# A change to a kernel

A Trainium2 kernel in Tile for eight cores. Each change is traced through the code before it is run; then its result is given, and at the end why.

## The inputs

From the reference program:

~~~python
D_MODEL = 1024
BATCH = 1
SEQ = 1024
DEPTH = 2
GRID_W = 64
CTX_LEN = 256
N_MIXERS = 2
D_FF = 4 * D_MODEL
NORM_EPS = 1e-6
LRU_WIDTH = D_MODEL
LRU_HEADS = 4
LRU_BLOCK = LRU_WIDTH // LRU_HEADS
LRU_CONV = 4
LRU_CONV_LEFT = 2
LRU_C = 8.0
N_DIRS = 2
HYENA_ORDER = 2
HYENA_CONV = 3
HYENA_CONV_LEFT = 1
FILTER_BANDS = 16
FILTER_EMB = 1 + 2 * FILTER_BANDS
FILTER_HIDDEN = 64
FILTER_TARGET = 1e-2
FAST_DECAY_PCT = 0.3
SLOW_DECAY_PCT = 1.5
kernel_name = 'hybrid_rglru_hyena_diffusion_block'
~~~

The reference program's inputs, by name, type and shape, before any split over the cores:

~~~text
x: bfloat16 [1, 1024, 1024]
c: bfloat16 [1, 1024]
ctx: bfloat16 [1, 256, 1024]
c_ctx: bfloat16 [1024]
ada_w: bfloat16 [2, 1024, 6144]
ada_b: bfloat16 [2, 6144]
norm_g: bfloat16 [2, 2, 1024]
mlp_w1: bfloat16 [2, 1024, 4096]
mlp_w2: bfloat16 [2, 4096, 1024]
lru_w_in: bfloat16 [1, 1024, 2048]
lru_b_in: bfloat16 [1, 2048]
lru_conv_w: bfloat16 [1, 4, 1024]
lru_conv_b: bfloat16 [1, 1024]
lru_w_a: bfloat16 [1, 2, 4, 256, 256]
lru_b_a: bfloat16 [1, 2, 4, 256]
lru_w_i: bfloat16 [1, 2, 4, 256, 256]
lru_b_i: bfloat16 [1, 2, 4, 256]
lru_lambda: bfloat16 [1, 2, 1024]
lru_w_out: bfloat16 [1, 1024, 1024]
lru_b_out: bfloat16 [1, 1024]
hy_w_in: bfloat16 [1, 1024, 3072]
hy_b_in: bfloat16 [1, 3072]
hy_conv_w: bfloat16 [1, 3, 3072]
hy_conv_b: bfloat16 [1, 3072]
hy_fw1: bfloat16 [1, 33, 64]
hy_fb1: bfloat16 [1, 64]
hy_fw2: bfloat16 [1, 64, 64]
hy_fb2: bfloat16 [1, 64]
hy_fw3: bfloat16 [1, 64, 64]
hy_fb3: bfloat16 [1, 64]
hy_fw4: bfloat16 [1, 64, 4096]
hy_freq: bfloat16 [1, 64]
hy_skip: bfloat16 [1, 2, 1024]
hy_w_out: bfloat16 [1, 1024, 1024]
hy_b_out: bfloat16 [1, 1024]
final_g: bfloat16 [1024]
~~~

## The kernel

This version passes the check below. Parts that the changes do not touch are left out, as marked.

~~~python
import numpy as np
import ml_dtypes
from contextlib import ExitStack
import concourse.bass as bass
import concourse.tile as tile
from concourse import mybir
F32 = mybir.dt.float32
BF = mybir.dt.bfloat16
A = mybir.AluOpType
AF = mybir.ActivationFunctionType
GROUPS = [list(range(8))]
EPS = 1e-6
L = 1024
PI = np.pi
NP = 4
TP = 32
# ... lines 17 to 30 left out
def _tables():
    f = np.arange(512)
    om = PI * (2 * f + 1) / 2048.0
    tp = np.arange(512)
    fw = np.zeros((128, 2, 4, 2, 512), np.float64)
    iv = np.zeros((128, 4, 2, 2, 512), np.float64)
    for par in range(2):
        t = 2 * tp + par
        ang = np.outer(t, om)
        for cs, fn in enumerate((np.cos, np.sin)):
# ... lines 41 to 43 left out
    t = np.linspace(0.0, 1.0, L, dtype=np.float32)[:, None]
    w = (np.float32(2.0 * PI / L) * np.arange(L, dtype=np.float32))[:, None]
    bands = np.linspace(1e-4, 15, 16, dtype=np.float32)
    pos = np.concatenate([t, np.cos(bands * w), -np.sin(bands * w)], axis=-1).astype(np.float32)
    order = np.concatenate([np.arange(0, L, 2), np.arange(1, L, 2)])
    posT = np.ascontiguousarray(pos[order].T)
    tneg = np.ascontiguousarray((-t[order, 0]).reshape(8, 128).T)
    deltas = np.abs(np.linspace(np.log(1e-2) / 1.5, np.log(1e-2) / 0.3, 1024, dtype=np.float32))
    return (fw.astype(ml_dtypes.bfloat16), iv.astype(ml_dtypes.bfloat16), posT,
            tneg.astype(np.float32), deltas.astype(np.float32)[None, :])
def kernel(tc, ins, outs):
    nc = tc.nc
    V, S, G, T, SY = nc.vector, nc.scalar, nc.gpsimd, nc.tensor, nc.sync
    fw_np, iv_np, pos_np, tneg_np, del_np = _tables()
    c_fw = nc.inline_tensor(fw_np, name="c_fw")
    c_iv = nc.inline_tensor(iv_np, name="c_iv")
    c_pos = nc.inline_tensor(pos_np, name="c_pos")
# ... lines 61 to 67 stand in the diff
    oth = pid // 2 * 256 + 128 - half * 128
    def gated(dma, gate):
        tc.add_manual_dep(dma.ins, gate.ins.name,
                          mybir.DependencyInfo(mybir.DependencyClass.Sync, mybir.DependencyReason.DATA),
                          reason="bulk load behind an exchange")
    es = ExitStack()
    with es:
        P = es.enter_context(tc.sbuf_pool(name="persist", bufs=1))
        ps_pool = es.enter_context(tc.psum_pool(name="psp", bufs=6))
        acc_pool = es.enter_context(tc.psum_pool(name="accp", bufs=1))
        def ps(dt=F32, shape=(128, 512)):
            return ps_pool.tile(list(shape), dt, name="ps", tag="ps")
        def accs():
# ... lines 81 to 87 stand in the diff
        cols = P.tile([128, 128], F32, name="cols")
        cc_raw = P.tile([128, 2, 8], BF, name="cc_raw")
        cond = P.tile([128, 8, 2], BF, name="cond")
        epsc = P.tile([128, 1], F32, name="epsc")
        modc = P.tile([128, 3, 48], F32, name="modc")
        gs = P.tile([128, 5, 8], F32, name="gs")
        xT = P.tile([128, 8, 128], F32, name="xT")
        FW = P.tile([128, 2, 4, 2, 512], BF, name="FW")
        WP = es.enter_context(tc.sbuf_pool(name="wp", bufs=1))
        wo_t = WP.tile([128, 8, 1024], BF, name="wo", tag="wo")
# ... lines 98 to 104 stand in the diff
        st = ExitStack()
# ... lines 106 to 111 stand in the diff
        wi = ins["lru_w_in"][0, :, :].rearrange("(k p) c -> p k c", p=128)
        S.preload_act_table_set("natural_log_exp_and_others")
        S.dma_start(out=cc_raw[:, 0, :], in_=ins["c"][0, :].rearrange("(p k) -> p k", p=128))
        S.dma_start(out=cc_raw[:, 1, :], in_=ins["c_ctx"][:].rearrange("(p k) -> p k", p=128))
# ... lines 116 to 152 stand in the diff
        def warm(n, src=None):
            src = wsrc[:] if src is None else src
# ... lines 155 to 162 stand in the diff
        yp = LP.tile([128, 1024], BF, name="yp")
        ss = SP_.tile([128, 2], F32, name="ss")
        rstd = SP_.tile([128, 2], F32, name="rstd")
        S.activation(yp[0:32, :], co[:], AF.Square, accum_out=ss[0:32, 1:2])
        V.tensor_scalar(ec[:], cc_raw[:], -80.0, None, A.max)
        S.activation(ec[:], ec[:], AF.Exp, scale=-1.0)
        V.tensor_scalar(ec[:], ec[:], 1.0, None, A.add)
        V.reciprocal(ec[:], ec[:])
# ... lines 171 to 176 stand in the diff
        dgx = SP_.tile([128, 128], BF, name="dgx")
# ... lines 178 to 197 stand in the diff
                T.matmul(pt[:, k * 64:(k + 1) * 64], lhsT=xo[:, k * 128:(k + 1) * 128], rhs=dgx[:, j * 64:j * 64 + 64],
                         start=True, stop=True)
            if j == 0:
                V.tensor_copy(xs[j][:].rearrange("p k t -> p (k t)"), pt[:])
            else:
                S.activation(xs[j][:].rearrange("p k t -> p (k t)"), pt[:], AF.Copy)
        warm(3)
# ... lines 205 to 221 stand in the diff
            src = ins[nm][0, :, 0, :, :].rearrange("e r c -> r e c")
            SY.dma_start(out=wg[:, gi, :, 0, :], in_=src[bass.ds(half * 128, 128), :, :])
            SY.dma_start(out=wg[:, gi, :, 1, :], in_=src[bass.ds(128 - half * 128, 128), :, :])
        adaB = SP_.tile([128, 8, 1280], BF, name="adaB")
        SY.dma_start(out=adaB[:, :, 0:512], in_=aw[0][:, :, bass.ds(pid * 512 + 2048, 512)])
        for h in range(2):
            SY.dma_start(out=adaB[:, 4 * h:4 * h + 4, 512:1280], in_=aw[1][:, 4 * h:4 * h + 4, bass.ds(pid * 768, 768)])
        adabB = SP_.tile([1, 1280], BF, name="adabB")
        SY.dma_start(out=adabB[:, 0:512], in_=ins["ada_b"][0:1, bass.ds(pid * 512 + 2048, 512)])
        SY.dma_start(out=adabB[:, 512:1280], in_=ins["ada_b"][1:2, bass.ds(pid * 768, 768)])
        SY.dma_start(out=rowsB[0:8, :], in_=ins["lru_b_out"][0, :].rearrange("(t p) -> t p", p=128))
        SY.dma_start(out=rowsB[8:16, :], in_=ins["hy_b_out"][0, :].rearrange("(t p) -> t p", p=128))
        SY.dma_start(out=rowsB[16:24, :], in_=ins["final_g"][:].rearrange("(t p) -> t p", p=128))
        hcw = ins["hy_conv_w"][0, :, :].rearrange("k (g c) -> k g c", g=3)
        SY.dma_start(out=rowsB[24:33, :], in_=hcw[:, :, bass.ds(own, 128)])
        hcb = ins["hy_conv_b"][0, :].rearrange("(g c) -> g c", g=3)
        SY.dma_start(out=rowsB[33:36, :], in_=hcb[:, bass.ds(own, 128)])
        hbi = ins["hy_b_in"][0, :].rearrange("(g c) -> g c", g=3)
        SY.dma_start(out=rowsB[36:39, :], in_=hbi[:, bass.ds(own, 128)])
        for k in range(0, 8, 2):
            SY.dma_start(out=wo_t[:, k:k + 2, :], in_=wrows(ins["lru_w_out"][0, :, :])[:, k:k + 2, :])
        tneg = P.tile([128, 8], F32, name="tneg")
        SY.dma_start(out=tneg[:], in_=c_tneg[:, :])
        fw4 = P.tile([64, 4, 128], BF, name="fw4")
        SY.dma_start(out=fw4[:], in_=ins["hy_fw4"][0, :, :].rearrange("f (g c) -> f g c", g=4)[:, :, bass.ds(own, 128)])
        delb = P.tile([128, 128], F32, name="delb")
        SY.dma_start(out=delb[:], in_=c_del[0, bass.ds(own, 128)].partition_broadcast(128))
        skip_row = P.tile([1, 256], BF, name="skip_row")
        SY.dma_start(out=skip_row[:], in_=ins["hy_skip"][:, :, :].rearrange("a o c -> a (o c)"))
        convb_row = P.tile([1, 3, 128], BF, name="convb_row")
        SY.dma_start(out=convb_row[:], in_=hcb[:, bass.ds(own, 128)].unsqueeze(0))
        for h in range(2):
            SY.dma_start(out=w1_t[:, 4 * h:4 * h + 4, :], in_=wrows(ins["mlp_w1"][0, :, :])[:, 4 * h:4 * h + 4, :])
# ... lines 255 to 258 left out
            load_fw(par, kt)
        pt = ps(BF, (128, 1024))
        T.transpose(pt[:, 0:64], rowsA[:], idb[0:64, 0:64])
        V.tensor_copy(cols[:, 0:64], pt[:, 0:64])
        dgc = [[LP.tile([128, 128], BF, name=f"dgc{j}{k}") for k in range(4)] for j in range(2)]
        for j in range(2):
            for k in range(4):
                G.tensor_scalar(dgc[j][k][:], idb[:], cols[:, 35 + 4 * j + k:36 + 4 * j + k], 0.0, A.mult, A.add)
        hb_ = LP.tile([128, 4], F32, name="hb_")
        sm = LP.tile([128, 8], F32, name="sm")
        lam = cols[:, 49:51]
        S.activation(sm[:, 0:2], lam, AF.Abs)
# ... lines 271 to 277 stand in the diff
        fsc = LP.tile([64, 4], F32, name="fsc")
        V.tensor_scalar(fsc[:, 3:4], cols[0:64, 54:55], float(1.0 / (2 * PI)), None, A.mult)
        V.tensor_scalar(fsc[:, 0:3], cols[0:64, 51:54], fsc[:, 3:4], None, A.mult)
        MAGIC = float(1.5 * 2 ** 23)
        h3 = LP.tile([64, 128], BF, name="h3")
        def filt_layer(li, hcur, kin):
            pt = ps()
            T.matmul(pt[0:64, 0:128], lhsT=fwf[0:kin, li, :], rhs=hcur[0:kin, :], start=True, stop=True)
            y = LP.tile([64, 128], F32, name="fy", tag="fy")
            V.tensor_scalar(y[:], pt[0:64, 0:128], fsc[:, 3:4], fsc[:, li:li + 1], A.mult, A.add)
            k_ = LP.tile([64, 128], F32, name="fk", tag="fk")
            V.tensor_scalar(k_[:], y[:], MAGIC, None, A.add)
            V.tensor_scalar(k_[:], k_[:], MAGIC, None, A.subtract)
            V.tensor_tensor(y[:], y[:], k_[:], A.subtract)
            hn = LP.tile([64, 128], F32, name=f"fh{li}") if li < 2 else h3
# ... lines 293 to 304 stand in the diff
            V.scalar_tensor_tensor(gs[:, idx, :], col(sl, v), 1.0, cols[:, grow:grow + 8], A.add, A.mult)
        make_gs(4, 2, 1, 0)
        make_gs(0, 0, 1, 0)
        shb = SP_.tile([128, 8, 2], BF, name="shb")
        V.tensor_copy(shb[:, :, 0], col(0, 0))
        V.tensor_copy(shb[:, :, 1], col(2, 0))
        w_s = SP_.tile([128, 8, 384], BF, name="w_s")
        w_c = SP_.tile([128, 8, 256], BF, name="w_c", tag="adaA")
        for k in range(8):
            V.tensor_scalar(w_c[:, k, :], w_raw[:, k, 128:384], gs[:, 4, k:k + 1], None, A.mult)
            if k < 4:
# ... lines 316 to 321 stand in the diff
        def bias_cols(js):
            pt = ps()
            for j in js:
                for k in range(8):
                    T.matmul(pt[:, 2 * j:2 * j + 2], lhsT=w_raw[:, k, j * 128:(j + 1) * 128], rhs=shb[:, k, :],
                             start=k == 0, stop=k == 7)
            for j in js:
                V.tensor_scalar(binc[:, 2 * j:2 * j + 2], pt[:, 2 * j:2 * j + 2], cols[:, 32 + j:33 + j], None, A.add)
        def r8(ap):
            return ap.rearrange("p (r t) -> p r t", r=8)
        def xl_ctx(j):
            pt = ps()
            for k in range(8):
                T.matmul(r8(pt[:, 0:256]), lhsT=w_c[:, k, j * 128:(j + 1) * 128], rhs=ca[:, :, k * 32:(k + 1) * 32],
                         start=k == 0, stop=k == 7)
            V.tensor_scalar(zp[j][:, 2:258], pt[:, 0:256], binc[:, 3 + 2 * j:4 + 2 * j], None, A.add)
        def conv_ctx(j):
            pt = ps()
            for k in range(4):
                T.matmul(pt[:, 0:256], lhsT=dgc[j][k][:], rhs=zp[j][:, k:k + 256], start=k == 0, stop=k == 3)
            V.tensor_scalar(xc[j][:, 0:256], pt[:, 0:256], cols[:, 43 + j:44 + j], None, A.add)
        def proj(i, c):
            pt = ps()
            for k in range(8):
                T.matmul(r8(pt[:]), lhsT=w_s[:, k, c * 128:(c + 1) * 128], rhs=xa[i][:, :, k * 64:(k + 1) * 64],
                         start=k == 0, stop=k == 7)
# ... lines 348 to 353 stand in the diff
            pt = ps()
            for k in range(4):
                T.matmul(r8(pt[:]), lhsT=dgc[j][k][:], rhs=zlat[j][:, 8 * hh:8 * hh + 8, k:k + 64],
                         start=k == 0, stop=k == 3)
            V.tensor_scalar(xc[j][:, c0:c0 + 512], pt[:], cols[:, 43 + j:44 + j], None, A.add)
        GC = float(np.sqrt(2.0 / np.pi))
        gate = LP.tile([128, 16, 64], BF, name="gate")
        zg = LP.tile([128, 16, 64], BF, name="zg")
        zq = [LP.tile([128, 8, 64], F32, name=f"zq{i}") for i in range(2)]
        def gate_z(i):
            pt = proj(i, 0)
            S.activation(zg[:, 8 * i:8 * i + 8, :], r8(pt[:]), AF.Identity, bias=binc[:, 0:1])
            G.tensor_tensor(zq[i][:], zg[:, 8 * i:8 * i + 8, :], zg[:, 8 * i:8 * i + 8, :], A.mult)
            G.tensor_scalar(zq[i][:], zq[i][:], GC * 0.044715, GC, A.mult, A.add)
            G.tensor_tensor(zq[i][:], zq[i][:], zg[:, 8 * i:8 * i + 8, :], A.mult)
# ... lines 369 to 376 stand in the diff
            c0, n = chunks[ci]
            for gi, store in ((0, tha), (1, thi)):
                pt = ps()
                for k in range(2):
                    T.matmul(pt[:, 0:n], lhsT=wg[:, gi, e, k, :], rhs=xc[k][:, c0:c0 + n], start=k == 0, stop=k == 1)
                t_ = LP.tile([128, n], BF if gi else F32, name=f"th{gi}{e}{ci}")
                S.activation(t_[:], pt[:, 0:n], AF.Tanh, bias=hb_[:, 2 * gi + e:2 * gi + e + 1], scale=0.5)
                store[(e, ci)] = t_
                if gi == 0:
                    S.activation(t_[:], t_[:], AF.Exp, bias=sm[:, 6 + e:7 + e], scale=sm[:, 6 + e:7 + e])
        def decay(e, ci, eng):
            c0, n = chunks[ci]
            a_ = tha[(e, ci)]
            q_ = LP.tile([128, n], F32, name=f"q{e}{ci}")
            eng.tensor_tensor(q_[:], a_[:], a_[:], A.mult)
            eng.tensor_scalar(q_[:], q_[:], -0.0625, 0.0625, A.mult, A.add)
            ix = thi[(e, ci)]
            V.scalar_tensor_tensor(ix[:], ix[:], 1.0, xc[0][:, c0:c0 + n], A.add, A.mult)
            qv[(e, ci)] = q_
        hs_ = [LP.tile([128, 1280], BF, name=f"h{e}") for e in range(2)]
# ... lines 397 to 403 stand in the diff
            c0, n = chunks[ci]
            a_, s_ = tha[(e, ci)], sv[(e, ci)]
            V.tensor_tensor(s_[:], s_[:], thi[(e, ci)][:], A.mult)
            h = hs_[e]
            if e == 0:
                init = 0.0 if ci == 0 else h[:, c0 - 1:c0]
                V.tensor_tensor_scan(h[:, c0:c0 + n], a_[:], s_[:], init, A.mult, A.add)
            else:
                init = 0.0 if ci == 0 else (h[:, 0:1] if ci == 2 else h[:, 768:769])
                V.tensor_tensor_scan(h[:, c0:c0 + n][:, ::-1], a_[:, ::-1], s_[:, ::-1], init, A.mult, A.add)
        V.tensor_scalar(sm[:, 2:4], lam, -1.0, 0.0, A.mult, A.max)
        V.tensor_tensor(sm[:, 4:6], sm[:, 0:2], sm[:, 2:4], A.add)
        V.tensor_scalar(sm[:, 6:8], sm[:, 4:6], -4.0, None, A.mult)
        V.tensor_scalar(hb_[:], cols[:, 45:49], 0.5, None, A.mult)
        warm(3)
        bias_cols((1, 2))
        xl_ctx(0)
        xl_ctx(1)
        f2 = filt_layer(1, f1, 64)
        xl_lat(0, 0)
        xl_lat(0, 1)
        filt_layer(2, f2, 64)
        S.preload_act_table_set("exp_and_others")
        conv_ctx(0)
        conv_ctx(1)
        for k in range(8):
            G.tensor_scalar(w_s[:, k, 0:128], w_raw[:, k, 0:128], gs[:, 0, k:k + 1], 0.0, A.mult, A.add)
        conv_lat(0, 0)
# ... lines 432 to 470 stand in the diff
        def out_half(hh):
            sl = slice(512 * hh, 512 * hh + 512)
            slh = slice(256 + 512 * hh, 768 + 512 * hh)
            V.tensor_tensor(yp[:, sl], hs_[0][:, slh], hs_[1][:, slh], A.add)
            V.tensor_tensor(yp[:, sl], yp[:, sl], g2d[:, sl], A.mult)
# ... lines 476 to 497 stand in the diff
            ga = cc.last_trigger
            cc.wait_inc(cc.sems[2], inch, acquire=[h3all[:]])
            cc.wait_inc(cc.sems[0], incb, acquire=[modB[:]])
            cc.wait_inc(cc.sems[3], inc, acquire=[Y[:, :, 64:128]])
            cc.wait_inc(cc.sems[1], inc, acquire=[Y[:, :, 0:64]])
        for h in range(2):
            d = SY.dma_start(out=w2_t[:, 2 * h:2 * h + 2, :], in_=wrows(ins["mlp_w2"][0, :, :])[:, 2 * h:2 * h + 2, :])
            gated(d, ga)
        S.preload_act_table_set("natural_log_exp_and_others")
        fw4s = P.tile([64, 2, 256], BF, name="fw4s")
# ... lines 508 to 516 stand in the diff
        def bc(c, n):
            return c.unsqueeze(2).broadcast_to([128, 8, n])
        def add_gate_bias(l, gv, brow):
            gb = P.tile([128, 8], F32, name=f"gb{l}{gv}")
            V.tensor_tensor(gb[:], col(l, gv), cols[:, brow:brow + 8], A.mult)
            V.tensor_tensor(xT[:], xT[:], bc(gb[:], 128), A.add)
        add_gate_bias(0, 2, 64)
        make_gs(1, 0, 4, 8)
        make_gs(2, 1, 1, 16)
        make_gs(3, 1, 4, 24)
        R = es.enter_context(tc.sbuf_pool(name="xch", bufs=1, side="right", reuse_waits="tile"))
        def acc1(i):
            return acc_pool.tile([128, 512], F32, name=f"acc{i}", tag=f"acc{i}")
        def squares(x_ap, n):
            sq = R.tile([128, 8, n], BF, name="sq", tag="hT" if n == 64 else f"sq{n}", bufs=2)
# ... lines 532 to 534 left out
        def rstd_of(sq, n):
            pt = acc1(1)
            for m in range(8):
                T.matmul(pt[:, 0:n], lhsT=ones[:], rhs=sq[:, m, :], start=m == 0, stop=m == 7)
            rs = R.tile([128, n], F32, name="rsb", tag=f"rsb{n}", bufs=2)
# ... lines 540 to 542 left out
        def scaled(x_ap, gi, n):
            t_ = R.tile([128, 8, n], F32, name="xg", tag="xg", bufs=2)
            V.tensor_tensor(t_[:], x_ap, bc(gs[:, gi, :], n), A.mult)
            return t_
        def modulated(t_, rs, l, sv):
            u = R.tile([128, 8, TP], BF, name="u", tag="u", bufs=4)
            V.tensor_tensor(t_, t_, rs.unsqueeze(1).broadcast_to([128, 8, TP]), A.mult)
            V.tensor_tensor(u[:], t_, bc(col(l, sv), TP), A.add)
            return u
        def xpiece(p):
            return xT[:, :, p * TP:(p + 1) * TP]
        def proj_half(wt, yin, l, gv, gi, h):
# ... lines 555 to 560 left out
            t_ = R.tile([128, 8, 64], F32, name="ph", tag="part", bufs=2)
            V.tensor_tensor(t_[:], acc[:].rearrange("p (m t) -> p m t", m=8), bc(col(l, gv), 64), A.mult)
            V.tensor_tensor(xT[:, :, ts], xT[:, :, ts], t_[:], A.add)
            sq = squares(xT[:, :, ts], 64)
            return sq, scaled(xT[:, :, ts], gi, 64)
        def norm_half(sq, n=64):
            return rstd_of(sq, n)
        def mlp_hidden(uall, w1):
            hT = R.tile([128, 4, 256], BF, name="hT", tag="hT", bufs=2)
            for mm in range(2):
                pt = ps()
                for m in range(2):
                    for k in range(8):
                        T.matmul(r8(pt[:, m * 256:(m + 1) * 256]),
                                 lhsT=w1[:, k, (2 * mm + m) * 128:(2 * mm + m + 1) * 128],
                                 rhs=uall[:, :, k * TP:(k + 1) * TP], start=k == 0, stop=k == 7)
                r_ = R.tile([128, 512], BF, name="relu", tag="relu", bufs=2)
# ... lines 578 to 580 left out
        def mlp_out(hT, w2):
            part = R.tile([128, 8, 8, TP], BF, name="part", tag="part", bufs=2)
            for mp in range(4):
                pt = ps()
# ... lines 585 to 591 left out
                if mp % 2 == 0:
                    S.activation(dst, src, AF.Copy)
# ... lines 594 to 596 left out
        def combine(p, rsx, l, eng=None):
# ... lines 598 to 602 left out
            else:
                s4 = R.tile([128, 4, 256], BF, name="s4", tag="part", bufs=2)
                s2 = R.tile([128, 2, 256], BF, name="s2", tag="relu", bufs=2)
                s1 = R.tile([128, 256], F32, name="s1", tag="ct", bufs=2)
                eng.tensor_tensor(s4[:], rsx[:, 0:4, :], rsx[:, 4:8, :], A.add)
                V.tensor_tensor(s2[:], s4[:, 0:2, :], s4[:, 2:4, :], A.add)
                V.tensor_tensor(s1[:], s2[:, 0, :], s2[:, 1, :], A.add)
                src = s1[:]
            t_ = R.tile([128, 8, TP], F32, name="ct", tag="ct", bufs=2)
            V.tensor_tensor(t_[:], src.rearrange("p (m t) -> p m t", m=8), bc(col(l, 5), TP), A.mult)
            V.tensor_tensor(xpiece(p), xpiece(p), t_[:], A.add)
            return squares(xpiece(p), TP)
        def buf(nm):
            return [R.tile([128, 8, 256], BF, name=f"{nm}{p}", tag=f"{nm}{p}") for p in range(NP)]
        AGP = "R p f -> S p R f"
        RSP = "R p (S f) -> S p R f"
# ... lines 619 to 621 left out
        uat = R.tile([128, NP, 8, 256], BF, name="uat", tag="uat")
        ua = [uat[:, p, :, :] for p in range(NP)]
        rx = buf("rx")
        ubt = R.tile([128, NP, 8, 256], BF, name="ubt", tag="ubt")
# ... lines 626 to 629 left out
        def hy_in_piece(p, uall):
            pv, px = ps(), ps()
            c0 = (p % 2) * TP
            for g3, o_ in ((0, pv[:, 0:256]), (1, pv[:, 256:512]), (2, px[:, 0:256])):
                for k in range(8):
                    T.matmul(r8(o_), lhsT=hy["win"][g3][:, k, :],
                             rhs=uall[:, :, k * TP:(k + 1) * TP], start=k == 0, stop=k == 7)
                if g3 < 2:
                    dst = zps[g3][:, 1, 8 * (p // 2):8 * (p // 2) + 8, c0:c0 + TP]
                else:
                    dst = zps[2][:, 8 * (p // 2):8 * (p // 2) + 8, 1 + c0:1 + c0 + TP]
                b_ = cols[:, 100 + g3:101 + g3]
                if g3 == 1:
                    V.tensor_scalar(dst, r8(o_), b_, None, A.add)
                else:
                    S.activation(dst, r8(o_), AF.Identity, bias=b_)
            if p % 2 == 1:
                j = slice(8 * (p // 2), 8 * (p // 2) + 8)
                for g3 in range(2):
                    z = zps[g3]
                    V.tensor_copy(z[:, 0, j, 1:64], z[:, 1, j, 0:63])
                    G.tensor_copy(z[:, 2, j, 0:63], z[:, 1, j, 1:64])
        coll = tc.collective(replica_groups=GROUPS, sems=12, shared_outs=[t[:] for t in rx] + [uat[:], ubt[:]])
        with coll as cc:
            sems = list(cc.sems)
            for h, (sq, xg) in ((1, pa0), (0, pa1)):
                rs = norm_half(sq)
                for sub in range(2):
                    p, tsl = 2 * h + sub, slice(sub * TP, (sub + 1) * TP)
                    u = modulated(xg[:, :, tsl], rs[:, tsl], 0, 3)
                    inc = cc.remote_dma_broadcast_einops(ua[p], flat(u[:]), remote_sem=sems[p], repeat=AGP)
                    cc.wait_inc(sems[p], inc, acquire=[ua[p]])
                if h == 0:
                    warm(6, sq[:, 0:8, :].rearrange("p m t -> p (m t)"))
            gu = cc.last_trigger
            ls.close()
            HY = es.enter_context(tc.sbuf_pool(name="hyena", bufs=1, reuse_waits="tile"))
# ... lines 667 to 670 left out
            whi = ins["hy_w_in"][0, :, :].rearrange("(k p) (g c) -> p k g c", p=128, g=3)
            for g3 in range(3):
                SY.dma_start(out=hyw[g3][:], in_=whi[:, :, g3, bass.ds(own, 128)])
            IV = WP.tile([128, 4, 2, 2, 512], BF, name="IV", tag="wo")
            for ft in range(4):
                SY.dma_start(out=IV[:, ft, :, :, :], in_=c_iv[:, ft, :, :, :])
            for g3 in range(2):
                z = HY.tile([128, 3, 16, 64], BF, name=f"zpad{g3}")
                G.memset(z[:, 0, :, 0:1], 0.0)
                G.memset(z[:, 2, :, 63:64], 0.0)
                zps[g3] = z
            zps[2] = HY.tile([128, 16, 66], BF, name="zpad2")
            G.memset(zps[2][:], 0.0)
            def send_part(p, hT):
                part = mlp_out(hT, w2_t)
                inc = cc.remote_dma_broadcast_einops(rx[p][:], part[:].rearrange("p r m t -> p (r m t)"),
                                                     remote_sem=sems[4 + p], rearrange=RSP)
                cc.wait_inc(sems[4 + p], inc, acquire=[rx[p][:]])
# ... lines 689 to 691 left out
            def next_n(p):
# ... lines 693 to 695 left out
                inc = cc.remote_dma_broadcast_einops(ub[p], flat(u[:]), remote_sem=sems[8 + p], repeat=AGP)
                cc.wait_inc(sems[8 + p], inc, acquire=[ub[p]])
                return cc.last_trigger
# ... lines 699 to 705 left out
            def filt_time(i0, i1):
                for i in range(i0, i1):
                    pt = ps()
                    T.matmul(pt[:], lhsT=h3all[:, i, :], rhs=fw4s[:].rearrange("f g c -> f (g c)"), start=True, stop=True)
                    dec = HY.tile([128, 128], BF, name="dec", tag="dec", bufs=2)
# ... lines 711 to 714 left out
                    aa = HY.tile([128, 2, 256], BF, name="aa", tag="eo", bufs=2)
# ... lines 716 to 719 left out
            def filt_norm():
                accn = acc1(0)
                for i in range(8):
                    ab = fst[i]
                    for o in range(2):
                        T.matmul(accn[:, 256 + o:257 + o], lhsT=ab[:, o * 128:(o + 1) * 128], rhs=ones[:, 0:1],
                                 start=i + o == 0, stop=i == 7, skip_group_check=True)
                    T.matmul(accn[0:1, 0:256], lhsT=ones[:, 0:1], rhs=ab, start=False, stop=i == 7, skip_group_check=True)
                skn = HY.tile([1, 256], F32, name="skn")
                V.tensor_tensor(skn[:], accn[0:1, 0:256], skip_row[:], A.mult)
                V.tensor_tensor(hsd[0:1, 0, 0, :], hsd[0:1, 0, 0, :], skn[:], A.add)
                V.reciprocal(rnc[:], accn[:, 256:258])
            def conv_weights():
# ... lines 733 to 736 left out
                for g3 in range(3):
                    for k in range(4):
                        G.tensor_scalar(dgh[g3][k][:], idb[:], cw[:, k, g3:g3 + 1], 0.0, A.mult, A.add)
                return cw
            def filt_freq(o, ft):
                pt = ps()
# ... lines 743 to 749 left out
                kk = HY.tile([128, 4, 128], BF, name="kk", tag="kk", bufs=2)
                S.activation(kk[:], pt[:].rearrange("p (g c) -> p g c", g=4), AF.Copy)
                ksd = KSD[:, o, ft, :, :]
                V.tensor_tensor(ksd[:, 0:2, :], kk[:, 0:2, :], kk[:, 2:4, :], A.add)
                V.tensor_tensor(ksd[:, 2:4, :], kk[:, 0:2, :], kk[:, 2:4, :], A.subtract)
                kb = KB[:, o, ft, :, :].rearrange("p (s r) c -> p s r c", s=2)
                ki = ksd.rearrange("p (s r) c -> p s r c", s=2)[:, :, 1, :]
                G.tensor_scalar(kb[:, :, 0, :], ki, -1.0, 0.0, A.mult, A.add)
                G.tensor_copy(kb[:, :, 1, :], ki)
# ... lines 759 to 770 left out
            next_c(2, G)
# ... lines 772 to 774 left out
            next_c(3, G)
# ... lines 776 to 790 left out
        wo2 = R.tile([128, 8, 1024], BF, name="wo2", tag="ubt")
        for k in range(0, 8, 2):
            gated(SY.dma_start(out=wo2[:, k:k + 2, :], in_=wrows(ins["hy_w_out"][0, :, :])[:, k:k + 2, :]), gn)
        w1_b = WP.tile([128, 8, 512], BF, name="w1b", tag="w1")
        w2_b = WP.tile([128, 4, 1024], BF, name="w2b", tag="w2")
        SY.dma_start(out=w1_b[:], in_=wrows(ins["mlp_w1"][1, :, :]))
        SY.dma_start(out=w2_b[:], in_=wrows(ins["mlp_w2"][1, :, :]))
        vT = HY.tile([128, 8, 128], BF, name="vT", tag="vT")
        x1T = HY.tile([128, 8, 128], BF, name="x1T", tag="x1T")
        def conv_t(g3, dst):
            for par in range(2):
                pt = ps()
                for kt in range(4):
# ... lines 804 to 808 left out
                    T.matmul(o_, lhsT=ones[:], rhs=dgh[g3][3][:], start=False, stop=True)
                S.activation(dst[:, par * 4:par * 4 + 4, :], pt[:].rearrange("p (a b) -> p a b", a=4), AF.Copy)
        x2c = HY.tile([128, 1024], BF, name="x2c", tag="hw2")
        def conv_x2():
            for hh in range(2):
                pt = ps()
# ... lines 815 to 822 left out
        def conv_freq(src, o, inv, fill1, fill2):
            def fwd(ft):
                pt = ps()
# ... lines 826 to 831 left out
                eo = HY.tile([128, 4, 128], BF, name="eo", tag="eo", bufs=2)
                S.activation(eo[:], pt[:].rearrange("p (g c) -> p g c", g=4), AF.Copy)
                sd = HY.tile([128, 4, 128], BF, name="sd", tag="sd", bufs=2)
                V.tensor_tensor(sd[:, 0:2, :], eo[:, 0:2, :], eo[:, 2:4, :], A.add)
                V.tensor_tensor(sd[:, 2:4, :], eo[:, 0:2, :], eo[:, 2:4, :], A.subtract)
                p1 = HY.tile([128, 4, 128], BF, name="p1", tag="p1", bufs=2)
# ... lines 838 to 888 left out
        with tc.collective(replica_groups=GROUPS, shared_outs=[Y2[:]], sems=2) as cc:
            for hh in range(2):
                inc = cc.remote_dma_broadcast_einops(Y2[:, :, hh * 64:(hh + 1) * 64], v3[:, hh * 512:(hh + 1) * 512],
                                                     remote_sem=cc.sems[hh], rearrange="R p (S t) -> S p R t")
            for hh in range(2):
                cc.wait_inc(cc.sems[hh], inc, acquire=[Y2[:, :, hh * 64:(hh + 1) * 64]])
# ... lines 895 to 902 left out
        coll = tc.collective(replica_groups=GROUPS, sems=12, shared_outs=[t[:] for t in rx] + [uat[:], obt[:]])
        with coll as cc:
            sems = list(cc.sems)
            for h, (sq, xg) in ((0, pa0), (1, pa1)):
                rs = norm_half(sq)
                for sub in range(2):
                    p, tsl = 2 * h + sub, slice(sub * TP, (sub + 1) * TP)
                    u = modulated(xg[:, :, tsl], rs[:, tsl], 1, 3)
                    inc = cc.remote_dma_broadcast_einops(ua[p], flat(u[:]), remote_sem=sems[p], repeat=AGP)
                    cc.wait_inc(sems[p], inc, acquire=[ua[p]])
                if h == 1:
                    warm(6, sq[:, 0:8, :].rearrange("p m t -> p (m t)"))
            def send_part2(p, hT):
                part = mlp_out(hT, w2_b)
                inc = cc.remote_dma_broadcast_einops(rx[p][:], part[:].rearrange("p r m t -> p (r m t)"),
                                                     remote_sem=sems[4 + p], rearrange=RSP)
                cc.wait_inc(sems[4 + p], inc, acquire=[rx[p][:]])
# ... lines 920 to 927 left out
            def fin_n(p):
# ... lines 929 to 942 left out
                inc = cc.remote_dma_broadcast_einops(ob[p], tok[:], remote_sem=sems[8 + p], repeat=AGP)
                cc.wait_inc(sems[8 + p], inc, acquire=[ob[p]])
# ... lines 945 to 961 left out
~~~

## The check

Each version is built for the chip and then run in the instruction-level simulator with its race detector on. The run must end, and the outputs must be finite and agree with the reference within bounds. A version can fail by a data race, a semaphore race, a deadlock, NaN or inf, wrong values, a read of memory that it has not written, or a refusal by the build. The simulator fills memory that was never written with NaN and refuses most reads of bytes that still belong to an earlier tile. Tile gives a tile its slot at its first write; tiles of one tag take their slots in the order in which the code first writes them, while other ready work may be reordered; a deadlock over slots is found when the kernel is built.

## Change 1, to the kernel above

~~~diff
--- before.py
+++ after.py
@@ -61,7 +61,6 @@
     c_tneg = nc.inline_tensor(tneg_np, name="c_tneg")
     c_del = nc.inline_tensor(del_np, name="c_del")
     c_idb = nc.inline_tensor(np.eye(128).astype(ml_dtypes.bfloat16), name="c_idb")
-    c_idf = nc.inline_tensor(np.eye(128).astype(np.float32), name="c_idf")
     pid = nc.partition_id()
     own = pid * 128
     half = pid % 2
@@ -81,7 +80,6 @@
             return [acc_pool.tile([128, 512], F32, name=f"acc{b}", tag=f"acc{b}") for b in range(2)]
         es.enter_context(tc.manual_schedule())
         idb = P.tile([128, 128], BF, name="idb")
-        idf = P.tile([128, 128], F32, name="idf")
         ones = P.tile([128, 128], BF, name="ones")
         rowsA = P.tile([64, 128], BF, name="rowsA")
         rowsB = P.tile([64, 128], BF, name="rowsB")
@@ -98,7 +96,7 @@
         w1_t = WP.tile([128, 8, 512], BF, name="w1", tag="w1")
         w2_t = WP.tile([128, 4, 1024], BF, name="w2", tag="w2")
         Y = WP.tile([128, 8, 128], BF, name="Y", tag="Y")
-        modB = WP.tile([80, 128], F32, name="modB")
+        modB = WP.tile([128, 8, 10], F32, name="modB")
         h3all = WP.tile([64, 8, 128], BF, name="h3all")
         ls = ExitStack()
         LP = ls.enter_context(tc.sbuf_pool(name="lru", bufs=1))
@@ -106,6 +104,7 @@
         SP_ = st.enter_context(tc.sbuf_pool(name="start", bufs=1, side="right"))
         xo = SP_.tile([128, 1024], BF, name="xo")
         co = SP_.tile([32, 1024], BF, name="co")
+        adabA = SP_.tile([1, 256], BF, name="adabA")
         adaA = SP_.tile([128, 8, 256], BF, name="adaA", tag="adaA")
         w_raw = SP_.tile([128, 8, 384], BF, name="w_raw")
         aw = [ins["ada_w"][l, :, :].rearrange("(p k) c -> p k c", p=128) for l in range(2)]
@@ -116,37 +115,34 @@
         SY.dma_start(out=co[:], in_=ins["ctx"][0, :, :])
         S.dma_start(out=idb[:], in_=c_idb[:, :])
         SY.dma_start(out=adaA[:], in_=aw[0][:, :, bass.ds(pid * 256, 256)])
+        SY.dma_start(out=adabA[:], in_=ins["ada_b"][0:1, bass.ds(pid * 256, 256)])
         for h in range(2):
             SY.dma_start(out=xo[h * 64:(h + 1) * 64, :], in_=ins["x"][0, bass.ds(pid * 64 + h * 512, 64), :])
-        adabA = SP_.tile([2, 256], BF, name="adabA")
-        SY.dma_start(out=adabA[:], in_=ins["ada_b"][0, bass.ds(pid * 256, 256)].partition_broadcast(2))
+        posT = LP.tile([33, 128], F32, name="posT")
         bi = ins["lru_b_in"][:, :]
         V.memset(rowsA[:], 0.0)
         V.memset(epsc[:], EPS)
         V.memset(ones[:], 1.0)
         V.memset(rowsB[:], 0.0)
         SY.dma_start(out=rowsA[0:32, :], in_=ins["norm_g"][:, :, :].rearrange("l s (t p) -> (l s t) p", p=128))
-        SY.dma_start(out=w_raw[:, :, 128:256], in_=wi[:, :, bass.ds(own + 1024, 128)])
-        SY.dma_start(out=w_raw[:, :, 256:384], in_=wi[:, :, bass.ds(oth + 1024, 128)])
         fwb = LP.tile([64, 3, 64], BF, name="fwb")
         wsrc = P.tile([128, 512], BF, name="wsrc")
         G.memset(wsrc[:], 0.0)
         zp = [LP.tile([128, 259 + 16 * 67], BF, name=f"zp{j}") for j in range(2)]
         for j in range(2):
             V.memset(zp[j][:], 0.0)
-        SY.dma_start(out=rowsA[32:33, :], in_=bi[:, bass.ds(own, 128)])
-        SY.dma_start(out=rowsA[33:34, :], in_=bi[:, bass.ds(own + 1024, 128)])
+        SY.dma_start(out=posT[:], in_=c_pos[:, bass.ds(own, 128)])
+        SY.dma_start(out=rowsA[32:34, :], in_=ins["lru_b_in"][0, :].rearrange("(g c) -> g c", g=2)[:, bass.ds(own, 128)])
         SY.dma_start(out=rowsA[34:35, :], in_=bi[:, bass.ds(oth + 1024, 128)])
-        SY.dma_start(out=rowsA[35:39, :], in_=ins["lru_conv_w"][0, :, bass.ds(own, 128)])
-        SY.dma_start(out=rowsA[39:43, :], in_=ins["lru_conv_w"][0, :, bass.ds(oth, 128)])
-        SY.dma_start(out=rowsA[43:44, :], in_=ins["lru_conv_b"][:, bass.ds(own, 128)])
-        SY.dma_start(out=rowsA[44:45, :], in_=ins["lru_conv_b"][:, bass.ds(oth, 128)])
-        SY.dma_start(out=idf[:], in_=c_idf[:, :])
+        SY.dma_start(out=w_raw[:, :, 128:256], in_=wi[:, :, bass.ds(own + 1024, 128)])
+        SY.dma_start(out=w_raw[:, :, 256:384], in_=wi[:, :, bass.ds(oth + 1024, 128)])
+        G.dma_start(out=rowsA[35:39, :], in_=ins["lru_conv_w"][0, :, bass.ds(own, 128)])
+        G.dma_start(out=rowsA[39:43, :], in_=ins["lru_conv_w"][0, :, bass.ds(oth, 128)])
+        G.dma_start(out=rowsA[43:44, :], in_=ins["lru_conv_b"][:, bass.ds(own, 128)])
+        G.dma_start(out=rowsA[44:45, :], in_=ins["lru_conv_b"][:, bass.ds(oth, 128)])
         G.dma_start(out=rowsA[45:47, :], in_=ins["lru_b_a"][0, :, 0, :])
         G.dma_start(out=rowsA[47:49, :], in_=ins["lru_b_i"][0, :, 0, :])
         G.dma_start(out=rowsA[49:51, :], in_=ins["lru_lambda"][0, :, :])
-        for i, nm in enumerate(("hy_fb1", "hy_fb2", "hy_fb3", "hy_freq")):
-            G.dma_start(out=rowsA[51 + i:52 + i, 0:64], in_=ins[nm][:, :])
         G.dma_start(out=fwb[0:33, 0, :], in_=ins["hy_fw1"][0, :, :])
         G.dma_start(out=fwb[:, 1, :], in_=ins["hy_fw2"][0, :, :])
         G.dma_start(out=fwb[:, 2, :], in_=ins["hy_fw3"][0, :, :])
@@ -155,8 +151,6 @@
             pt = acc_pool.tile([128, 512], F32, name="warm", tag="acc1")
             for _ in range(n):
                 T.matmul(pt[:], lhsT=idb[:], rhs=src, start=True, stop=True)
-        posT = LP.tile([33, 128], F32, name="posT")
-        SY.dma_start(out=posT[:], in_=c_pos[:, bass.ds(own, 128)])
         def wrows(ap):
             return ap.rearrange("(k p) f -> p k f", p=128)
         ec = SP_.tile([128, 2, 8], F32, name="ec")
@@ -171,6 +165,8 @@
         V.tensor_tensor(cond[:].rearrange("p k q -> p q k"), cc_raw[:], ec[:], A.mult)
         S.activation(rstd[0:32, 1:2], ss[0:32, 1:2], AF.Ln, bias=epsc[0:32, :], scale=1.0 / 1024)
         S.activation(rstd[0:32, 1:2], rstd[0:32, 1:2], AF.Exp, scale=-0.5)
+        for i, nm in enumerate(("hy_fb1", "hy_fb2", "hy_fb3", "hy_freq")):
+            S.dma_start(out=rowsA[51 + i:52 + i, 0:64], in_=ins[nm][:, :])
         S.activation(yp[:], xo[:], AF.Square, accum_out=ss[:, 0:1])
         S.activation(rstd[:, 0:1], ss[:, 0:1], AF.Ln, bias=epsc[:], scale=1.0 / 1024)
         S.activation(rstd[:, 0:1], rstd[:, 0:1], AF.Exp, scale=-0.5)
@@ -178,20 +174,22 @@
         dgk = SP_.tile([32, 32], BF, name="dgk")
         V.tensor_scalar(dgk[:], idb[0:32, 0:32], rstd[0:32, 1:2], None, A.mult)
         xs = [SP_.tile([128, 8, 64], BF, name=f"xs{j}") for j in range(2)]
-        cs_ = SP_.tile([128, 8, 32], BF, name="cs_")
-        mrowA = SP_.tile([2, 256], F32, name="mrowA")
-        modA = SP_.tile([32, 128], F32, name="modA")
-        ca = SP_.tile([128, 8, 256], BF, name="ca")
+        cs_ = SP_.tile([128, 264], BF, name="cs_")
+        ca = SP_.tile([128, 8, 264], BF, name="ca")
         xa = [SP_.tile([128, 8, 512], BF, name=f"xa{j}") for j in range(2)]
         pc = ps()
         for k in range(8):
             T.matmul(pc[:, k * 32:(k + 1) * 32], lhsT=co[:, k * 128:(k + 1) * 128], rhs=dgk[:], start=True, stop=True)
-        V.tensor_copy(cs_[:].rearrange("p k t -> p (k t)"), pc[:, 0:256])
+        V.tensor_copy(cs_[:, 0:256], pc[:, 0:256])
         pt = ps()
-        for k in range(8):
-            T.matmul(pt[0:2, 0:256], lhsT=cond[:, k, :], rhs=adaA[:, k, :], start=k == 0, stop=k == 7)
+        for j in range(2):
+            for k in range(8):
+                T.matmul(pt[:, 2 * j:2 * j + 2], lhsT=adaA[:, k, j * 128:(j + 1) * 128], rhs=cond[:, k, :],
+                         start=k == 0, stop=False)
+            T.matmul(pt[:, 2 * j:2 * j + 2], lhsT=adabA[:, j * 128:(j + 1) * 128], rhs=ones[0:1, 0:2],
+                     start=False, stop=True)
+        V.tensor_copy(cs_[:, 256:264].bitcast(F32), pt[:, 0:4])
         V.tensor_scalar(dgx[:], idb[:], rstd[:, 0:1], None, A.mult)
-        V.tensor_tensor(mrowA[:], pt[0:2, 0:256], adabA[:], A.add)
         for j in range(2):
             pt = ps()
             for k in range(8):
@@ -205,17 +203,14 @@
         pxT = ps(BF, (128, 1024))
         for j in range(8):
             T.transpose(pxT[:, j * 128:(j + 1) * 128], xo[:, j * 128:(j + 1) * 128], idb[:])
-        with tc.collective(replica_groups=GROUPS, shared_outs=[t[:] for t in [modA, ca] + xa], sems=4) as cc:
+        with tc.collective(replica_groups=GROUPS, shared_outs=[t[:] for t in [ca] + xa], sems=3) as cc:
             def gather(dst, src, i):
                 inc = cc.remote_dma_broadcast_einops(dst[:], src, remote_sem=cc.sems[i], repeat="R p f -> S p R f")
                 cc.wait_inc(cc.sems[i], inc, acquire=[dst[:]])
                 return cc.last_trigger
-            gather(ca, cs_[:].rearrange("p k t -> p (k t)"), 1)
-            inc = cc.remote_dma_broadcast_einops(modA[:], mrowA[:], remote_sem=cc.sems[0],
-                                                 repeat="R q (j c) -> S (R q j) c", sizes={"c": 128})
-            cc.wait_inc(cc.sems[0], inc, acquire=[modA[:]])
-            gather(xa[0], xs[0][:].rearrange("p k t -> p (k t)"), 2)
-            g1 = gather(xa[1], xs[1][:].rearrange("p k t -> p (k t)"), 3)
+            gather(ca, cs_[:], 0)
+            gather(xa[0], xs[0][:].rearrange("p k t -> p (k t)"), 1)
+            g1 = gather(xa[1], xs[1][:].rearrange("p k t -> p (k t)"), 2)
         gated(SY.dma_start(out=w_raw[:, :, 0:128], in_=wi[:, :, bass.ds(own, 128)]), g1)
         wg = LP.tile([128, 2, 2, 2, 128], BF, name="wg")
         for gi, nm in enumerate(("lru_w_a", "lru_w_i")):
@@ -271,7 +266,6 @@
         S.activation(sm[:, 0:2], sm[:, 0:2], AF.Exp, scale=-1.0)
         S.activation(sm[:, 0:2], sm[:, 0:2], AF.Ln, bias=1.0)
         S.preload_act_table_set("silu_and_others")
-        V.tensor_copy(xT[:], pxT[:].rearrange("p (a b) -> p a b", a=8))
         fwf = LP.tile([64, 3, 64], F32, name="fwf")
         V.tensor_copy(fwf[0:33, 0, :], fwb[0:33, 0, :])
         V.tensor_copy(fwf[:, 1:3, :], fwb[:, 1:3, :])
@@ -293,12 +287,9 @@
             S.activation(hn[:], y[:], AF.Sin, scale=6.283185)
             return hn
         f1 = filt_layer(0, posT, 33)
-        warm(2)
-        pt = ps()
-        T.transpose(pt[:, 0:32], modA[:], idf[0:32, 0:32])
-        mv = pt[:, 0:32].rearrange("p (r q j) -> p r q j", r=8, q=2)
+        mv = ca[:, :, 256:264].bitcast(F32).rearrange("p r (j q) -> p r j q", q=2)
         for q, sl in ((1, 2), (0, 0)):
-            V.tensor_copy(modc[:, sl, 0:16].rearrange("p (r j) -> p r j", r=8), mv[:, :, q, :])
+            V.tensor_copy(modc[:, sl, 0:16].rearrange("p (r j) -> p r j", r=8), mv[:, :, :, q])
         def col(sl, v):
             return modc[:, sl, v * 8:(v + 1) * 8]
         def make_gs(idx, sl, v, grow):
@@ -316,6 +307,7 @@
                 G.tensor_scalar(w_s[:, k, 128:384], w_raw[:, k, 128:384], gs[:, 0, k:k + 1], 0.0, A.mult, A.add)
         for k in range(4, 8):
             V.tensor_scalar(w_s[:, k, 128:384], w_raw[:, k, 128:384], gs[:, 0, k:k + 1], None, A.mult)
+        V.tensor_copy(xT[:], pxT[:].rearrange("p (a b) -> p a b", a=8))
         binc = LP.tile([128, 6], F32, name="binc")
         zlat = [zp[j][:, 259:].rearrange("p (r c) -> p r c", r=16) for j in range(2)]
         xc = [LP.tile([128, 1280], BF, name=f"xc{j}") for j in range(2)]
@@ -348,6 +340,9 @@
             return pt
         def xl_lat(i, j):
             pt = proj(i, 1 + j)
+            if i == 1:
+                V.tensor_scalar(zlat[j][:, 8 * i:8 * i + 8, 2:66], r8(pt[:]), binc[:, 2 + 2 * j:3 + 2 * j], None, A.add)
+                return
             S.activation(zlat[j][:, 8 * i:8 * i + 8, 2:66], r8(pt[:]), AF.Identity, bias=binc[:, 2 + 2 * j:3 + 2 * j])
         def conv_lat(hh, j):
             c0 = 256 + 512 * hh
@@ -369,8 +364,8 @@
         def gate_t(i):
             S.activation(gate[:, 8 * i:8 * i + 8, :], zq[i][:], AF.Tanh)
         def gate_m(i):
-            G.tensor_scalar(gate[:, 8 * i:8 * i + 8, :], gate[:, 8 * i:8 * i + 8, :], 1.0, 0.0, A.add, A.add)
-            G.tensor_tensor(gate[:, 8 * i:8 * i + 8, :], gate[:, 8 * i:8 * i + 8, :], zg[:, 8 * i:8 * i + 8, :], A.mult)
+            g_ = gate[:, 8 * i:8 * i + 8, :]
+            V.scalar_tensor_tensor(g_, g_, 1.0, zg[:, 8 * i:8 * i + 8, :], A.add, A.mult)
         chunks = [(0, 256), (256, 512), (768, 512)]
         tha, thi, qv = {}, {}, {}
         def gates(e, ci):
@@ -397,7 +392,7 @@
         sv = {}
         def root(e, ci):
             n = chunks[ci][1]
-            s_ = LP.tile([128, n], BF, name="s", tag=f"s{n}", bufs=2)
+            s_ = LP.tile([128, n], BF, name="s", tag=f"s{n}", bufs=3 if n == 512 else 2)
             S.activation(s_[:], qv[(e, ci)][:], AF.Sqrt)
             sv[(e, ci)] = s_
         def scan(e, ci):
@@ -432,39 +427,39 @@
         conv_lat(0, 1)
         gates(0, 0)
         gates(1, 0)
-        bias_cols((0,))
+        xl_lat(1, 0)
         decay(0, 0, V)
         decay(1, 0, V)
         gates(0, 1)
+        xl_lat(1, 1)
         decay(0, 1, V)
-        gate_z(0)
+        gates(1, 1)
         S.preload_act_table_set("sqrt_and_others")
+        conv_lat(1, 0)
+        conv_lat(1, 1)
+        decay(1, 1, V)
+        bias_cols((0,))
         root(0, 0)
         root(1, 0)
         root(0, 1)
-        xl_lat(1, 0)
-        xl_lat(1, 1)
+        root(1, 1)
+        S.preload_act_table_set("exp_and_others")
+        gate_z(0)
         scan(0, 0)
         scan(1, 0)
+        gate_z(1)
+        gates(1, 2)
         scan(0, 1)
-        conv_lat(1, 0)
-        conv_lat(1, 1)
-        gate_z(1)
-        S.preload_act_table_set("exp_and_others")
+        decay(1, 2, V)
         gate_t(0)
-        gates(1, 2)
-        gate_m(0)
-        decay(1, 2, V)
         gates(0, 2)
         decay(0, 2, V)
         gate_t(1)
-        gates(1, 1)
-        gate_m(1)
-        decay(1, 1, V)
         S.preload_act_table_set("sqrt_and_others")
         root(1, 2)
         root(0, 2)
-        root(1, 1)
+        gate_m(0)
+        gate_m(1)
         scan(1, 2)
         scan(0, 2)
         g2d = gate[:].rearrange("p a b -> p (a b)")
@@ -476,22 +471,21 @@
         out_half(1)
         scan(1, 1)
         out_half(0)
-        mrowB = LP.tile([1, 1280], F32, name="mrowB")
-        for c0, n in ((0, 512), (512, 384), (896, 384)):
-            pt = ps()
+        mB = LP.tile([128, 10], F32, name="mB")
+        pt = ps()
+        for j in range(10):
             for k in range(8):
-                T.matmul(pt[0:1, 0:n], lhsT=cond[:, k, 0:1], rhs=adaB[:, k, c0:c0 + n], start=k == 0, stop=False)
-            T.matmul(pt[0:1, 0:n], lhsT=ones[0:1, 0:1], rhs=adabB[:, c0:c0 + n], start=False, stop=True)
-            S.activation(mrowB[:, c0:c0 + n], pt[0:1, 0:n], AF.Copy)
+                T.matmul(pt[:, j:j + 1], lhsT=adaB[:, k, j * 128:(j + 1) * 128], rhs=cond[:, k, 0:1],
+                         start=k == 0, stop=False)
+            T.matmul(pt[:, j:j + 1], lhsT=adabB[:, j * 128:(j + 1) * 128], rhs=ones[0:1, 0:1], start=False, stop=True)
+        S.activation(mB[:], pt[:, 0:10], AF.Copy)
         prB = ps(BF, (128, 1024))
         T.transpose(prB[:, 0:64], rowsB[:], idb[0:64, 0:64])
         V.tensor_copy(cols[:, 64:128], prB[:, 0:64])
-        warm(2, yp[:, 512:1024])
-        warm(5, yp[:, 0:512])
+        warm(4, yp[:, 512:1024])
         with tc.collective(replica_groups=GROUPS, shared_outs=[Y[:], modB[:], h3all[:]], sems=4) as cc:
             inch = cc.remote_dma_broadcast_einops(h3all[:], h3[:], remote_sem=cc.sems[2], repeat="R p c -> S p R c")
-            incb = cc.remote_dma_broadcast_einops(modB[:], mrowB[:], remote_sem=cc.sems[0],
-                                                  repeat="R q (j c) -> S (R q j) c", sizes={"c": 128})
+            incb = cc.remote_dma_broadcast_einops(modB[:], mB[:], remote_sem=cc.sems[0], repeat="R p c -> S p R c")
             for hh, sem in ((1, cc.sems[3]), (0, cc.sems[1])):
                 inc = cc.remote_dma_broadcast_einops(Y[:, :, hh * 64:(hh + 1) * 64], yp[:, hh * 512:(hh + 1) * 512],
                                                      remote_sem=sem, rearrange="R p (S t) -> S p R t")
@@ -508,9 +502,7 @@
         fv = fw4[:].rearrange("f g c -> f (g c)")
         G.tensor_tensor(fw4s[:, 0, :], fv[:, 0:256], fv[:, 256:512], A.add)
         G.tensor_tensor(fw4s[:, 1, :], fv[:, 0:256], fv[:, 256:512], A.subtract)
-        pt = ps()
-        T.transpose(pt[:, 0:80], modB[:], idf[0:80, 0:80])
-        mv = pt[:, 0:80].rearrange("p (r j) -> p r j", r=8)
+        mv = modB[:]
         V.tensor_copy(modc[:, 0, 16:48].rearrange("p (r j) -> p r j", r=8), mv[:, :, 0:4])
         V.tensor_copy(modc[:, 1, :].rearrange("p (r j) -> p r j", r=8), mv[:, :, 4:10])
         st.close()
~~~

### Trace

**Step 1. Hunks in order.**
- Constants: `c_idf` and `idf` go.
- `modB`: [80,128] F32 becomes [128,8,10] F32.
- `adabA`: [2,256] becomes [1,256], loaded earlier.
- Start loads: `posT` moves up; `rowsA` rows 32 and 33 join in one DMA; rows 35–44 move to the GpSimd queue, rows 51–54 to the Scalar queue; the `w_raw` loads come later.
- First modulation: output is now [128,4] in PSUM, copied as F32 into `cs_[:, 256:264]`; `cs_` is [128,264], `ca` [128,8,264].
- Collective: sems 4 to 3; `modA` goes.
- `xT` copy out of `pxT` moves after the `w_s` scaling.
- `mv` reads `ca`; transpose and `warm(2)` go.
- `xl_lat` for i=1 goes to Vector; `gate_m` goes from two GpSimd operations to one Vector operation.
- Tag `s512`: bufs 2 to 3; the mixer sequence is reordered.
- `mrowB` becomes `mB` [128,10]; its send and its reader change; fewer warm matmuls.

**Step 2. Is a removed name still read?** Both printed uses of `idf`, the transposes of `modA` and `modB`, are removed, as are the printed uses of `mrowA` and `mrowB`. Whether an omitted line names `idf` cannot be seen, though the omitted parts are declared untouched by the change.

**Step 3. Start loads.** The new source `lru_b_in[0,:]` as (g c), g=2, sliced at `own`, gives columns own and own+1024, the same two rows as the two old DMAs. Rows 34, 35–38, 39–42, 43, 44, 45–50 and 51–54 remain covered once each. `V.memset(rowsA[:], 0.0)` stands before all of them in program order, so each queue gets a tracked write-after-write wait. The reader, `T.transpose(pt[:, 0:64], rowsA[:], ...)`, comes after the last load. `adabA` has the dtype and source of the passing version without the broadcast, so no cast appears. `posT` is loaded before `filt_layer(0, posT, 33)`.

Could the four small Scalar DMAs close a cycle? They wait on the Vector memset, which waits on none of the activations before them. No.

**Step 4. First modulation matmul.** For j=0, k=0: `lhsT=adaA[:, 0, 0:128]` is [128,128], `rhs=cond[:, 0, :]` is [128,2], out `pt[:, 0:2]`, `start=True`. For k=7: accumulate. Then `adabA[:, 0:128]` as [1,128] times `ones[0:1, 0:2]` adds the bias to both columns; `ones` was set by `V.memset(ones[:], 1.0)`.

For j=1, `start=True` clears the written-bits of the whole bank, group 0's too. Does this lose group 0? The Trainium skill's PSUM page says that bits are cleared, not data, and that harm comes only to a group still open. Group 0 ended with its bias matmul, so nothing adds to columns 0:2 afterwards.

`V.tensor_copy(cs_[:, 256:264].bitcast(F32), pt[:, 0:4])` writes 16 bytes at offset 512, aligned to 4, in SBUF: a legal Vector operation with one PSUM input.

**Step 5. Gather and the view on `ca`.** `gather(ca, cs_[:], 0)` repeats "R p f -> S p R f": rank r's 264 elements go to `ca[:, r, :]`, 8 × 264. All bytes of `cs_` are written: 0:256 by the copy of `pc`, 256:264 by the copy above, both before the send.

The view `ca[:, :, 256:264].bitcast(F32)` has rank step 264 bf16 = 132 words and offset 128 words, both whole. Word index is 2j+q, so `(j q)` with q=2 is right. `modc[:, sl, r*2+j]` receives channel 256r+128j+p, as `pid * 256` on rank r demands; rank 7, j=1 gives column 15. For q=1 it fills slice 2, for q=0 slice 0, as before.

Can raw F32 halves in a bf16 tile be harmed? A low half may look like a bf16 NaN. The send has equal dtypes on both ends and so converts nothing; matmuls read `k*32:(k+1)*32`, ending at 256. No printed arithmetic reads 256:264 as bf16. How the simulator treats such bits in a copy, the Trainium skill does not say; this leaves a small doubt.

**Step 6. Semaphores.** `sems=3`, indices 0, 1, 2 with `ca`, `xa[0]`, `xa[1]`, each with its own increment and wait acquiring its own destination. `modA` is gone from `shared_outs`, and its send and wait went together. `g1` is still the last trigger. The `modc` copies read `ca` after its acquire.

**Step 7. `pxT` held longer.** Tag `ps` has six slots. From `pc`: `pc`, the modulation tile, two for `xs`, `pxT`, then printed tiles for `rowsA` and filter layer 0. By then `pc` has been evacuated by the copy into `cs_`. The `xT` copy follows in Vector order before `bias_cols((1, 2))`, and waits on nothing later. Slots do not run out on the printed lines. `xT` is first read in `add_gate_bias`, much later.

**Step 8. Reordered mixer.**
- `xl_lat(1, j)` reads `binc` columns 2 and 4, written by `bias_cols((1, 2))`. Its Vector form has a PSUM input, SBUF output and a [128,1] scalar.
- `gates(1, 1)` reads `xc[:, 256:768]`, written by `conv_lat(0, 0)` and `conv_lat(0, 1)`, both above.
- `conv_lat(1, j)` follows both `xl_lat(1, j)`; `gates(1, 2)` follows that.
- `bias_cols((0,))` precedes `gate_z(0)`, which reads `binc[:, 0:1]`.
- Tables: four roots after `sqrt_and_others`; Tanh and Exp after `exp_and_others`; two roots after the next sqrt preload.

**Step 9. Slots of `s512`.** First writes: (0,1) slot 0, (1,1) slot 1, (1,2) slot 2, (0,2) again slot 0. The last needs `scan(0, 1)` finished, and that stands before `root(0, 2)`. The holder of slot 1, read by the late `scan(1, 1)`, blocks nobody. With two slots (1,2) would have taken slot 0 and (0,2) waited on `scan(1, 2)`; that question falls away with three. Tag `s256` has two tiles for two slots.

Reverse scans run (1,0), (1,2), (1,1): the inits `h[:, 0:1]` and `h[:, 768:769]` exist when read.

**Step 10. `gate_m`.** `(gate + 1) * zg` equals the old pair. Input and output coincide exactly, both SBUF. It follows both `gate_t` and precedes `out_half`.

**Step 11. Second modulation.** Ten groups one after another in one bank, each closed by its bias matmul; columns 0–3 use `adaB` 0:512, 4–9 use 512:1280. `mB` gets 0:10, all written. The send fills `modB[:, r, :]`, 10 words. `wait_inc(cc.sems[0], incb, acquire=[modB[:]])` covers the later `mv = modB[:]`. `mv[:, :, 0:4]` to column 16+4r+j and `4:10` to 6r+j match `pid*512+2048` and `pid*768`.

**Step 12. Space.** Removed `mrowB` (5,120 B), `mrowA`, `modA` and `idf` exceed the growth of 1,024 B for `s512`, 144 B in `ca` and `cs_`, and 40 B for `mB`.

**Step 13. Weighing.** No fault was found on the printed lines. The riskiest new access is the F32 view of `ca[:, :, 256:264]`; it is closed by `cc.wait_inc(cc.sems[i], inc, acquire=[dst[:]])` and by the copy into `cs_[:, 256:264]` before the send. What remains is how the builder and simulator take the bitcast, and any unseen use of `idf`. The forecast is a pass.

Verdict before the run: it passes the check (chance of passing: 84 in 100).

### Result

The version produced NaN or inf.

~~~text
concourse.bass_interp.WorkerFailure: Worker process crashed during simulation: 1 (exit code 1), 3 (exit code 1), 5 (exit code 1), 6 (exit code 1)
Worker 1 raised bass_rust.NonfiniteError: cs__205 has 4 nan elements, 0.011837121212121212%
(The other workers' errors are in this exception's `raised`, and on stderr.)
~~~

## Trying a fix

Step 5 named this access but left it as a small doubt. The message counts 4 NaN elements in `cs__205`, 0.011837121212121212% of 33,792 = 128 × 264: all of `cs_`, counted as bf16. `V.tensor_copy(cs_[:, 256:264].bitcast(F32), pt[:, 0:4])` puts four F32 words per partition there. The low half of a word is arbitrary mantissa bits; when bits 14 to 7 are all ones, it reads as a bf16 NaN or inf. `gather(ca, cs_[:], 0)` likely triggers the count, being the one printed read of the whole tile. The change set this off by appending the words to a bf16 tile. A repair must transport the same bytes as F32: a word made of two finite bf16 values is finite too. `cs_` and `ca` both get it, so that the send keeps equal dtypes on both ends. One send and three semaphores remain; `mB` and `modB` are already F32.

~~~diff
--- before.py
+++ after.py
@@ -175,11 +175,11 @@
         V.tensor_scalar(dgk[:], idb[0:32, 0:32], rstd[0:32, 1:2], None, A.mult)
         xs = [SP_.tile([128, 8, 64], BF, name=f"xs{j}") for j in range(2)]
-        cs_ = SP_.tile([128, 264], BF, name="cs_")
-        ca = SP_.tile([128, 8, 264], BF, name="ca")
+        cs_ = SP_.tile([128, 132], F32, name="cs_")
+        ca = SP_.tile([128, 8, 132], F32, name="ca")
         xa = [SP_.tile([128, 8, 512], BF, name=f"xa{j}") for j in range(2)]
         pc = ps()
         for k in range(8):
             T.matmul(pc[:, k * 32:(k + 1) * 32], lhsT=co[:, k * 128:(k + 1) * 128], rhs=dgk[:], start=True, stop=True)
-        V.tensor_copy(cs_[:, 0:256], pc[:, 0:256])
+        V.tensor_copy(cs_[:, 0:128].bitcast(BF), pc[:, 0:256])
         pt = ps()
         for j in range(2):
@@ -189,5 +189,5 @@
             T.matmul(pt[:, 2 * j:2 * j + 2], lhsT=adabA[:, j * 128:(j + 1) * 128], rhs=ones[0:1, 0:2],
                      start=False, stop=True)
-        V.tensor_copy(cs_[:, 256:264].bitcast(F32), pt[:, 0:4])
+        V.tensor_copy(cs_[:, 128:132], pt[:, 0:4])
         V.tensor_scalar(dgx[:], idb[:], rstd[:, 0:1], None, A.mult)
         for j in range(2):
@@ -288,5 +288,5 @@
             return hn
         f1 = filt_layer(0, posT, 33)
-        mv = ca[:, :, 256:264].bitcast(F32).rearrange("p r (j q) -> p r j q", q=2)
+        mv = ca[:, :, 128:132].rearrange("p r (j q) -> p r j q", q=2)
         for q, sl in ((1, 2), (0, 0)):
             V.tensor_copy(modc[:, sl, 0:16].rearrange("p (r j) -> p r j", r=8), mv[:, :, :, q])
@@ -325,5 +325,5 @@
             pt = ps()
             for k in range(8):
-                T.matmul(r8(pt[:, 0:256]), lhsT=w_c[:, k, j * 128:(j + 1) * 128], rhs=ca[:, :, k * 32:(k + 1) * 32],
+                T.matmul(r8(pt[:, 0:256]), lhsT=w_c[:, k, j * 128:(j + 1) * 128], rhs=ca[:, :, k * 16:(k + 1) * 16].bitcast(BF),
                          start=k == 0, stop=k == 7)
             V.tensor_scalar(zp[j][:, 2:258], pt[:, 0:256], binc[:, 3 + 2 * j:4 + 2 * j], None, A.add)
~~~

The send now names F32 elements on both sides, while the matmuls see only finite bf16 values in words 0:128. Byte counts stay 528 per partition in `cs_` and 4,224 in `ca`, with unchanged offsets, and the semaphores are untouched. The new risk is the narrowing bitcast of a strided slice, where the failing version only widened; a later fault may also have been hidden by the early stop. A pass remains likely. Chance of passing: 85 in 100.

The patched version passed the check.

The pass confirms that finite bf16 pairs and modulation words travel together as F32, and that the narrowing bitcast builds. Bytes, offsets, order and the change's aims stay as they were, so the patch only quiets the check; it was not run on a chip. "A repair must transport the same bytes as F32" is too strong: finite bf16 parts summed after the gather would also satisfy a finiteness check. Whether the send raised the error remains unshown.

## Why change 1 failed

Rule, from the message with the printed dtypes: data seen as bf16 are tested for finiteness as bf16, even where F32 words were written into them. The tile and the send were both BF, and the patch made both F32, so the runs do not show which of the two types the test goes by.

Before the change, `cs_` held only bf16 results, and the modulation had its own F32 tiles, `mrowA` and `modA`, and its own send. On a chip nothing printed would go wrong, and only the checker objects.

The trace in hindsight. Step 5 met the cause and let it go. It wrote "A low half may look like a bf16 NaN", then answered a different question: whether the send converts and whether printed arithmetic reads 256:264 as bf16. Both answers hold, but neither says that the checker ignores such bits. It called the rest "a small doubt", and step 13 forecast a pass with that doubt open. Step 13 also named the view of `ca` as the riskiest access and called it closed by the wait and by the order of the copy; neither bears on NaN patterns.

The check as printed fails a version for NaN or inf, and both `cs_` and its send were typed BF. Counting would have settled the weight: `cs_` takes 128 × 4 = 512 low halves per core. If their bits are random, about 1 in 258 is a NaN pattern, so about two per core are expected, and on eight cores a hit was nearly certain.

`mB` and `modB`, in step 11, are declared F32 and do not share the fault; the patched version passed with them as they stood.

To carry over. When F32 data are packed through `bitcast` into a tile declared bf16, count the low halves and expect some to be NaN patterns to a checker that tests the data as bf16.
